# A change to a kernel

A Trainium2 kernel in raw Bass. Each change is traced through the code before it is run; then its result is given, and at the end why.

## The inputs

From the reference program:

~~~python
D_MODEL = 1024
BATCH = 1
SEQ = 256
DEPTH = 1
CHUNK = 64
Q_BLOCK = 128
N_MEM = 256
EPS = 1e-6
SB_HD = 128
SB_HEADS = D_MODEL // SB_HD
SB_W = SB_HEADS * SB_HD
ML_HEADS = 4
ML_HD = D_MODEL // ML_HEADS
ML_W = ML_HEADS * ML_HD
X_HEADS = 4
X_HD = D_MODEL // X_HEADS
X_W = X_HEADS * X_HD
CONV_W = 4
D_FF = 4 * D_MODEL
N_BRANCH = 3
IN_SIZES = (SB_W, SB_W, SB_W, ML_W, ML_W, ML_W, ML_W, ML_HEADS, ML_HEADS, X_W, N_BRANCH * D_MODEL)
IN_SPLITS = tuple(int(v) for v in np.cumsum(IN_SIZES)[:-1])
N_IN = int(sum(IN_SIZES))
HEAD_DIM = 64
N_ATT_HEADS = 12
ATT_WIDTH = N_ATT_HEADS * HEAD_DIM
DILATED_PATTERNS = ((128, 1), (512, 4), (2048, 16))
ATT_BLOCK = 128
SSM_EXPAND = 2
SSM_INNER = SSM_EXPAND * D_MODEL
SSM_HEAD_DIM = 64
SSM_HEADS = SSM_INNER // SSM_HEAD_DIM
SSM_GROUPS = 8
SSM_STATE = 128
SSM_CONV = 4
SSM_CHUNK = 128
CONV_DIM = SSM_INNER + 2 * SSM_GROUPS * SSM_STATE
FFN_HIDDEN = 4 * D_MODEL
N_BRANCHES = 2
IN_PROJ_WIDTH = sum(IN_SPLITS_2)
def setup_inputs(seed=0):
    out = dict(first_inputs(seed))
    for name, value in second_inputs(seed + 1).items():
        if name != "x":
            out[name + "_2"] = value
    return out
def setup_inputs(seed=0):
    import zlib
    import numpy as np
    out = dict(_drawn_inputs(seed))
    spreads = {}
    factors = {'g_mix': 3.634,
     'b_gate': 8.0,
     'conv_b': 64.0,
     'ml_norm_g': 40.872,
     'g_mem': 8.0,
     'q_norm_g': 8.0,
     'k_norm_g': 8.0,
     'g_mlp': 8.453,
     'b_gate_2': 200.0,
     'conv_b_2': 200.0,
     'norm_mix_pre_w_2': 8.0,
     'dt_bias_2': 3.97,
     'd_skip_2': 64.0,
     'ssm_norm_w_2': 64.0,
     'norm_mix_post_w_2': 64.0,
     'norm_ffn_pre_w_2': 64.0,
     'norm_ffn_post_w_2': 64.0,
     'a_log_2': 3.349}
    for name, (base, spread) in spreads.items():
        noise = np.random.default_rng([zlib.crc32(name.encode()), seed]).standard_normal(out[name].shape)
        drawn = base * np.exp(spread * noise) if base else spread * noise
        out[name] = jnp.asarray(drawn.astype(out[name].dtype))
    for name, factor in factors.items():
        out[name] = (out[name] * factor).astype(out[name].dtype)
    return out
~~~

## The kernel

This version passes the check below. Parts that the changes do not touch are left out, as marked.

~~~python
import concourse.bass as bass
from concourse import mybir
from contextlib import ExitStack
FP32 = mybir.dt.float32
FP32R = mybir.dt.float32r
ALU = mybir.AluOpType
ACT = mybir.ActivationFunctionType
AXX = mybir.AxisListType.X
P = 128
T = 256
D = 1024
KT = D // P
CW = 256
EPS = 1e-6
SLOTS = 3
STAGES = (("cross", 12), ("stick", 12), ("mlstm", 16), ("gx", 8), ("gs", 8), ("gm", 8), ("out", 4), ("up", 16),
          ("down", 16), ("att", 9), ("ssm", 24), ("ga", 8), ("gq", 12), ("out2", 4), ("up2", 16), ("down2", 16))
def unit_tables():
# ... lines 19 to 25 stand in the diff
SBQ, SBK, SBV, MLQ, MLK, MLV, MLO, MLI = (n * D for n in range(8))
XQ = MLI + 8
GATE = XQ + D
AQ, AK, AV = 0, 768, 1536
SZ = 2304
SX = SZ + 2048
SB_ = SX + 2048
SC = SB_ + 1024
SDT = SC + 1024
GATE2 = SDT + 32
H0, M0, Y0 = 0, 8, 16
H2, M2 = M0, H0
YSB, YML, YX = Y0, Y0 + 8, Y0 + 16
YAT, YSS = Y0, Y0 + 6
U0 = 8
SQ = 4400
OPND = 40
TAB = 40 * KT + 20
PARAM_TILES = (
# ... lines 45 to 47 left out
    (("b_gate", 24), ("conv_b_2", 32), ("ssm_norm_w_2", 16), ("b_gate_2", 16), ("norm_mix_post_w_2", 8),
     ("norm_ffn_pre_w_2", 8)),
)
def param_columns():
    col = {}
    for t, tile in enumerate(PARAM_TILES):
        at = 0
        for name, rows in tile:
            col[name] = t * P + at
            at += rows
# ... lines 58 to 65 left out
def build(nc, a, out):
    ctx = ExitStack()
    with ctx:
        def sb(name, shape, dt=FP32):
            return ctx.enter_context(nc.sbuf_tensor(name, shape, dt))
        sems = {}
        def S(name):
            if name not in sems:
                sems[name] = ctx.enter_context(nc.semaphore(name))
            return sems[name]
        raw = sb("raw", [P, SLOTS, KT, CW])
        w_hi = sb("w_hi", [P, SLOTS, KT, CW], FP32R)
        w_lo = sb("w_lo", [P, SLOTS, KT, CW], FP32R)
        x_hl = sb("x_hl", [P, OPND, 2, T], FP32R)
        x_hi, x_lo = (x_hl[:, :, n, :] for n in range(2))
        res = sb("res", [P, KT, T])
        mix = sb("mix", [P, KT, T])
# ... lines 83 to 88 left out
        thin_hi, thin_lo = (x_hl[:, n].rearrange("p a b -> p (a b)")[:, 0:40 * KT] for n in (30, 31))
        small = sb("small", [P, 640])
        arena = sb("arena", [P, 7600])
        ps = ctx.enter_context(nc.psum_tensor("ps", [P, 8, 512], FP32))
        col = param_columns()
        def cells(at, *dims):
            n = 1
            for d in dims:
                n *= d
            v = arena[:, at:at + n]
            if len(dims) == 2:
                return v.rearrange("p (a b) -> p a b", a=dims[0])
            if len(dims) == 3:
                return v.rearrange("p (a b c) -> p a b c", a=dims[0], b=dims[1])
            return v
        def bank(b, *dims):
            v = ps[:, b, :]
# ... lines 106 to 110 left out
        def pc(name, k=0):
            return pcol[:, col[name] + k:col[name] + k + 1]
        def rows(t, at, n):
            return t[:, at:at + n, :]
        def need(eng, name, n):
            if n > 0:
                eng.wait_ge(S(name), n)
# ... lines 118 to 123 left out
        x_row = cells(7168, T)
        n_hi, n_lo = (x_hl[:, n:n + 2].rearrange("p a b c -> p (a b c)")[:, 0:768].rearrange("p (h c) -> p h c", h=2)
                      for n in (M0, M0 + 2))
        ones_r, later_r = (x_hi[:, M0 + 4, n * P:(n + 1) * P] for n in range(2))
# ... lines 128 to 132 left out
        def cols_of(w, k0, nk, at, n=CW):
            return w[k0 * P:(k0 + nk) * P, at:at + n].rearrange("(k p) n -> p k n", p=P)
        def halves(w, k0, at, nk=KT):
            h = nk // 2
            return [(cols_of(w, k0 + n, h, at), n, h, 0, CW) for n in (h, 0)]
        def load(eng, u, parts):
            s = u % SLOTS
            need(eng, f"w_split{s}", u // SLOTS)
# ... lines 141 to 143 left out
        def split_hi(act, u):
            s, n = u % SLOTS, u // SLOTS
            act.wait_ge(S(f"w_in{s}"), n * 32 + (32 if s == 2 else 0))
            need(act, f"unit{s}", n)
            nc.scalar.copy(w_hi[:, s], raw[:, s]).then_inc(S(f"w_hi{s}"), 1)
        def split_lo(dve, u):
            s = u % SLOTS
            dve.wait_ge(S(f"w_hi{s}"), u // SLOTS + 1)
            nc.vector.tensor_tensor(w_lo[:, s], raw[:, s], w_hi[:, s].bitcast(FP32), ALU.subtract)\
                .then_inc(S(f"w_split{s}"), 1)
        def finished(eng, u):
            eng.wait_ge(S(f"unit{u % SLOTS}"), u // SLOTS + 1)
        def evacuated(eng, u):
            eng.wait_ge(S(f"bank{u % SLOTS}"), BANKED[u] + 1)
        def taken(u):
            return S(f"bank{u % SLOTS}")
        def unit_bank(u):
            return bank(u % SLOTS, 2, CW)
        def products(pe, u, o, at, tok, nk=KT, out_=None, start=True, stop=True, lo=None, k0=0):
            s = u % SLOTS
            dst = unit_bank(u)[:, o] if out_ is None else out_
            for k in range(k0, nk):
                if lo is not None:
                    name, before, per = lo
                    pe.wait_ge(S(name), before + k // per + 1)
                for m, (wt, xt) in enumerate(((w_hi, x_hi), (w_hi, x_lo), (w_lo, x_hi))):
                    if tok:
                        l, r = xt[:, at + k, o * P:(o + 1) * P], wt[:, s, k, :]
                    else:
                        l, r = wt[:, s, k, o * P:(o + 1) * P], xt[:, at + k, :]
# ... lines 174 to 179 stand in the diff
                for m, (wt, xt) in enumerate(((thin_hi, x_hi), (thin_hi, x_lo), (thin_lo, x_hi))):
                    last = nc.tensor.matmul(dst, wt[:, c], xt[:, at + k, :], start=k == 0 and m == 0,
                                            stop=k == KT - 1 and m == 2)
            return last
        memt = cells(5120, KT, T)
        c_kq, c_v, c_sq, c_r, c_kqn, c_p, c_pT = (cells(0, 4, T), cells(1024, 2, T), cells(1536, 4, T), cells(2560, 2, T),
                                                  cells(3072, 4, T), cells(4096, 2, T), cells(4608, 2, T))
        g_out, g_arow, g_bsum, g_top, g_one = (cells(5120, 2, T)[0:4], *(cells(n, T)[0:4] for n in (5632, 5888, 6144, 6400)))
        g_lf, g_zf, g_zi = (cells(n, T)[0:4] for n in (6656, 6912, 7168))
        s_q, s_k, s_v, s_e, s_p, s_n, s_ls = (cells(0, 2, T), cells(512, 2, T), cells(1024, 2, T), cells(1536, 2, 384),
                                              cells(2304, 2, 384), cells(3072, 2, 384), cells(3840, 2, 384))
        m_qkp, m_cv, m_v, m_o = cells(4608, 4, 260), cells(5648, 4, T), cells(6672, 2, T), cells(0, 2, T)
# ... lines 192 to 197 stand in the diff
        d_xp, d_cv, d_z = cells(0, 4, 260), cells(1040, 4, T), cells(2064, 2, T)
        d_ab, d_cb, d_xd, d_ec, d_sq, d_r, d_y = (cells(3584, 4, T), cells(4624, 384), cells(5008, 2, T), cells(5520, 4, 384),
                                                  cells(2576, 2, T), cells(3088, T), cells(7056, 2, T))
        y_f, y_g, y_res = cells(0, 2, D), cells(2048, D), cells(4400, 2, D)
        y_sq = [cells(n, T) for n in (3072, 3328, 3584, 3840, 6448, 6704, 6960, 7216)]
        y_ss = small[:, 210:218].rearrange("p (t c) -> p t c", t=2)
        y_bias, y_rs = small[:, 218:220], small[:, 220:222]
        def y_bank(c, t):
            return bank(3 + c % 2 * 2 + t, T)
        def y_cols(c, n=CW):
            return slice(c * n, (c + 1) * n)
        def decay(j):
            return d_ec if j else rows(mix, 0, 6).rearrange("p a b -> p (a b)").rearrange("p (h c) -> p h c", h=4)
        def dt_columns():
            return ps[:, 7, T:T + P].rearrange("p (a b c) -> p a b c", a=2, b=2)
        def rs_row():
            return cells(4096, T)
# ... lines 215 to 218 left out
        def U(stage, i, n=0, per=1):
            return BASE[stage] + per * i + n
# ... lines 221 to 225 left out
        def _(sp):
            def quarters(dst, src, name):
                for n in (0, 4):
                    sp.dma_start(dst[:, n:n + 4], src[:, n:n + 4]).then_inc(S(f"{name}{n}"), 16)
            def gated(stage, w, wp, gate):
                for i in range(4):
                    load(sp, U(stage, i, 0, 2), halves(w, 0, i * CW + gate))
                    load(sp, U(stage, i, 1, 2), halves(wp, 0, i * CW))
            def plain(stage, w, n):
                for i in range(n):
                    load(sp, U(stage, i), halves(w, 0, i * CW))
            def deep(stage, w):
                for i in range(16):
                    load(sp, U(stage, i), halves(w, i % 4 * KT, i // 4 * CW))
# ... lines 240 to 260 left out
            gated("gx", w_in, a["w_x_proj"][0], GATE + 2 * D)
            gated("gs", w_in, a["w_sb_proj"][0], GATE)
            gated("gm", w_in, a["w_ml_proj"][0], GATE + D)
            plain("out", a["w_out"][0], 4)
            plain("up", a["w_ff1"][0], 16)
            deep("down", a["w_ff2"][0])
# ... lines 267 to 277 left out
            for i in range(4):
                load(sp, U("gq", i, 0, 3), halves(w_in2, 0, i * CW + GATE2 + D))
                for kb in range(2):
                    load(sp, U("gq", i, 1 + kb, 3), halves(a["w_ssm_proj_2"][0], kb * KT, i * CW))
# ... lines 282 to 290 left out
        def _(pool):
# ... lines 292 to 294 left out
            pool.dma_start(a["rows"][0:2, 0:4].rearrange("r h t -> h r t"), g_out).then_inc(S("thin_out"), 16)
            pool.wait_ge(S("thin_out"), 16)
            pool.wait_ge(S("y_lo"), 8)
# ... lines 298 to 301 left out
            def bias(j):
# ... lines 303 to 307 left out
            pool.dma_start(a["rows"][2], t_acs).then_inc(S("thin_out"), 16)
# ... lines 309 to 312 left out
            for j in range(8):
                pool.wait_ge(S("rnn_e"), j + 4)
                pool.dma_start(d_ab, a["rows"][2, 4 * j:4 * j + 4, :].partition_broadcast(P)).then_inc(S("rnn_bc"), 16)
# ... lines 316 to 318 left out
        def _(act):
            ahead = iter(range(len(FILLED)))
            chain = Chain(act, S("act_chain"))
# ... lines 322 to 327 left out
            def evac(u, dst, func=ACT.Copy):
                finished(act, u)
                A(dst, unit_bank(u), func).then_inc(taken(u), 1)
            def split():
                split_hi(act, next(ahead))
# ... lines 333 to 341 left out
            def early_hi(u):
                next(ahead)
                for n in (0, 4):
                    act.wait_ge(S(f"w_early{u}_{n}"), 16)
                    A(w_hi[:, u, n:n + 4], raw[:, u, n:n + 4], ACT.Copy)\
                        .then_inc(S(f"w_hi{u}_half" if n == 0 else f"w_hi{u}"), 1)
            def x_square(b):
                v = slice(2 * b, 2 * b + 2)
                A(mix[:, v], res[:, v], ACT.Square).then_inc(S("x_sq"), 1)
            def x_normed(b):
                act.wait_ge(S("x_n"), b + 1)
                A(rows(x_hi, H0 + 2 * b, 2), mix[:, 2 * b:2 * b + 2], ACT.Copy).then_inc(S("xn_hi"), 1)
# ... lines 354 to 358 left out
            for b in range(4):
# ... lines 360 to 362 left out
                last.then_inc(S("x_hi"), 1)
# ... lines 364 to 370 left out
            def cross_v(i):
# ... lines 372 to 377 left out
                last.then_inc(taken(u), 1)
# ... lines 379 to 389 left out
            def gate_logs():
# ... lines 391 to 393 left out
                A(g_lf, g_lf, ACT.Ln, bias=1.0).then_inc(S("thin_sp"), 1)
            def cross(i, j):
# ... lines 396 to 415 left out
                A(rows(x_hi, 2 * j + YX, 2), bank(6, 2, T), ACT.Copy).then_inc(S("y_hi"), 1)
                if i < 4:
                    cross_v(i)
                else:
                    evac(U("cross", i, 2, 3), s_v)
                    A(x_hi[:, M0 + 4], cst[:, P:3 * P], ACT.Copy).then_inc(S("sums_r"), 1)
            for i in range(1, 5):
                cross(i, i - 1)
            def stick_logs(j):
                act.wait_ge(S("s_z"), j + 1)
                A(s_e, ps[:, 3:5, 0:384], ACT.Abs, scale=P ** -0.5).then_inc(S("s_abs"), 1)
                act.wait_ge(S("s_abs"), j + 1)
                chain(A(s_e, s_e, ACT.Exp, scale=-1.0))
                A(s_p, s_e, ACT.Ln, bias=1.0).then_inc(S("s_sp"), 1)
# ... lines 430 to 435 left out
            def stick_out(j):
                act.wait_ge(S("s_y"), j + 1)
                A(rows(x_hi, 2 * j + YSB, 2), bank(7, 2, T), ACT.Copy).then_inc(S("y_hi"), 1)
# ... lines 439 to 447 left out
            def first_tap(pad, dst, name, tiles):
                for n in range(4):
                    last = A(dst[:, n], pad[:, n, 0:T], ACT.Identity, bias=pc("conv_b" + name, tiles[n]),
                             scale=pc("conv_w" + name, tiles[n]))
                return last
            def mlstm_tap(i):
                evacuated(act, U("mlstm", i, 0, 4))
                evacuated(act, U("mlstm", i, 1, 4))
                need(act, "rnn_s", i)
# ... lines 457 to 470 left out
            def mlstm_gate(j):
                evacuated(act, U("mlstm", j, 3, 4))
                A(m_o, m_o, ACT.Sigmoid).then_inc(S("m_o"), 1)
            def mlstm_out(j):
                act.wait_ge(S("rnn_y"), j + 1)
                A(rows(x_hi, 2 * j + YML, 2), m_hm, ACT.Copy).then_inc(S("y_hi"), 1)
# ... lines 477 to 508 left out
            def gate(u, k, n, b_gate):
                finished(act, u)
                act.wait_ge(S("p_used"), n + 1)
                for c in range(2):
                    last = A(gt[:, c], unit_bank(u)[:, c], ACT.Sigmoid, bias=pc(b_gate, k + c))
                last.then_inc(taken(u), 1)
            def mixed(i, n, at=M0):
                act.wait_ge(S("p_used"), n + 2)
                A(rows(x_hi, 2 * i + at, 2), rows(mix, 2 * i, 2), ACT.Copy).then_inc(S("mix_hi"), 1)
            def gated(stage, i, k, n, b_gate="b_gate"):
                split()
                gate(U(stage, i, 0, 2), 2 * i + k, n, b_gate)
                split()
            mlstm_exps(3)
            gated("gx", 0, 16, 0)
            gated("gx", 1, 16, 1)
            mlstm_square(3)
            gated("gx", 2, 16, 2)
            tables()
            mlstm_norm(3)
# ... lines 529 to 538 stand in the diff
                A(rows(cells(SQ, KT, T), at, 2), rows(src, at, 2), ACT.Square).then_inc(S("n_sq"), 1)
            def high(src, g, b, at=H0, name="n_hi"):
                for k in (2 * b, 2 * b + 1):
                    A(x_hi[:, at + k], src[:, k], ACT.Identity, scale=pc(g, k)).then_inc(S(name), 1)
            def inverse(n, power=-0.5):
                act.wait_ge(S("n_ss"), n + 1)
                chain(A(rs_row(), bank(7, T), ACT.Ln, bias=eps, scale=1.0 / D))
                A(rs_row(), rs_row(), ACT.Exp, scale=power).then_inc(S("n_r"), 1)
            for b in range(4):
                if b < 3:
                    split()
                evacuated(act, U("out", b))
                high(res, "g_mlp", b)
                squares(res, 2 * b)
            split()
# ... lines 554 to 559 left out
            def hidden(stage, c0, extra=None):
                for c in range(16):
                    u = U(stage, c)
                    f = cells(512 * (c % 2), 2, T)
                    finished(act, u)
                    A(f, unit_bank(u), ACT.Relu).then_inc(taken(u), 1)
                    split()
                    if extra is not None:
                        extra(c)
                    act.wait_ge(S("f_sq"), c + c0 + 1)
                    A(rows(x_hi, 2 * c + U0, 2), cells(1024 + 512 * (c % 2), 2, T), ACT.Copy).then_inc(S("f_hi"), 1)
            def deep(dst, done0, stop, g=None):
                for b in range(16):
                    if b < stop:
                        split()
                    if b % 4 == 3:
                        act.wait_ge(S(f"deep{b // 4 % 2}"), b // 8 + done0 + 2)
                        if g is not None:
                            high(dst, g, b // 4, H0, "b_hi")
                        squares(dst, b // 4 * 2)
# ... lines 580 to 583 left out
            for b in range(4):
                act.wait_ge(S("n_t"), b + 1)
                high(cells(2048, KT, T), "norm_mix_pre_w_2", b, H2)
            A(neg_a, a_log, ACT.Exp).then_inc(S("dt_a"), 1)
            A(thin_hi, tab[:, 0:40 * KT], ACT.Copy).then_inc(S("thin_hi"), 1)
            def step_sizes():
                act.wait_ge(S("thin_b"), 2)
                chain(A(t_sp, t_z, ACT.Abs))
                chain(A(t_sp, t_sp, ACT.Exp, scale=-1.0))
                A(t_sp, t_sp, ACT.Ln, bias=1.0).then_inc(S("thin_sp"), 1)
            def att_exps(j):
                act.wait_ge(S("soft_mx"), j + 5)
                for h in range(4):
                    for t, v in enumerate((slice(0, P), slice(P, 384))):
                        last = A(a_p[:, h, v], a_p[:, h, v], ACT.Exp, bias=ax[:, 4 * t + h:4 * t + h + 1],
                                 accum_out=ax[:, 8 + 4 * t + h:9 + 4 * t + h])
                last.then_inc(S("soft_p"), 1)
            def att_turned(j):
                act.wait_ge(S("soft_t"), j + 5)
                A(a_pT, ps[:, 3:7, 0:384], ACT.Copy).then_inc(S("soft_pt"), 1)
            def att_out(j):
                act.wait_ge(S("soft_y"), j + 5)
                A(rows(x_hi, 2 * j + YAT, 2), bank(7, 2, T), ACT.Copy).then_inc(S("y_hi"), 1)
# ... lines 607 to 618 left out
            def ssm_tap(i):
                evacuated(act, U("ssm", i, 0, 3))
                evacuated(act, U("ssm", i, 1, 3))
                need(act, "d_L", i)
# ... lines 623 to 628 left out
            def ssm_exponents(j):
                act.wait_ge(S("rnn_bc"), 16 * j + 80)
                act.wait_ge(S("rnn_num"), j + 4)
                for h in range(4):
                    for s, (lo, hi, at) in enumerate(((0, T, 0), (P, T, T))):
                        last = A(decay(j)[:, h, at:at + hi - lo], d_ab[:, h, lo:hi], ACT.Relu,
                                 bias=acs[:, s, 4 * j + h:4 * j + h + 1], scale=-1.0)
# ... lines 636 to 645 left out
            def ssm_out(j):
                act.wait_ge(S("rnn_y"), j + 5)
                A(rows(x_hi, 2 * j + YSS, 2), d_y, ACT.Copy).then_inc(S("y_hi"), 1)
# ... lines 649 to 680 left out
            gated("ga", 1, 0, 13, "b_gate_2")
            ssm_square(7)
            gated("ga", 2, 0, 14, "b_gate_2")
# ... lines 684 to 686 left out
            gated("ga", 3, 0, 15, "b_gate_2")
            for i in range(4):
                gate(U("gq", i, 0, 3), 2 * i + 8, 16 + i, "b_gate_2")
# ... lines 690 to 693 left out
            for b in range(4):
# ... lines 695 to 697 left out
                squares(mix, 2 * b)
# ... lines 699 to 706 left out
            def final_square(c, t):
                if t == 0:
                    finished(act, U("down2", 4 * c + 3))
# ... lines 710 to 717 left out
                        final_square(b // 4, t)
            act.wait_ge(S("y_bias"), 1)
            for t in range(2):
                final_square(3, t)
                act.wait_ge(S("y_sq"), 7 + t)
                chain(A(y_rs[:, t:t + 1], y_ss[:, t, 3:4], ACT.Ln, bias=y_bias[:, t:t + 1], scale=1.0 / D))
                A(y_rs[:, t:t + 1], y_rs[:, t:t + 1], ACT.Exp, scale=-0.5).then_inc(S("y_rs"), 1)
        @block.vector
        def _(dve):
            ahead = iter(range(len(FILLED)))
            chain = Chain(dve, S("dve_chain"))
            V = nc.vector
            tt, ts, stt = V.tensor_tensor, V.tensor_scalar, V.scalar_tensor_tensor
            def split():
                split_lo(dve, next(ahead))
# ... lines 733 to 738 stand in the diff
            def low(at, src, hi_name, n, lo_name, k=2):
                dve.wait_ge(S(hi_name), n)
                tt(rows(x_lo, at, k), src, rows(x_hi, at, k).bitcast(FP32), ALU.subtract).then_inc(S(lo_name), 1)
            for n, name in enumerate(("p_used", "q_proj", "deep0", "deep1")):
                V.memset(small[:, 200 + n:201 + n], 0.0).then_inc(S(name), 1)
            def mem_pair(b):
                dve.wait_ge(S("mem_sq"), b + 1)
                v = cells(2048, KT, T)
                tt(v[:, 2 * b], v[:, 2 * b], v[:, 2 * b + 1], ALU.add).then_inc(S("mem_pair"), 1)
            for b in range(4):
                v = slice(2 * b, 2 * b + 2)
                dve.wait_ge(S(f"mem_in{b // 2 * 4}"), 16)
                tt(cells(2048, KT, T)[:, v], memt[:, v], memt[:, v], ALU.mult).then_inc(S("mem_sq"), 1)
                if b:
                    mem_pair(b - 1)
            mem_pair(3)
            dve.wait_ge(S("pcol"), 16)
            for b in range(4):
                dve.wait_ge(S("mem_hi"), b + 1)
                for k in (2 * b, 2 * b + 1):
                    last = stt(x_lo[:, M0 + k], memt[:, k], pc("g_mem", k), x_hi[:, M0 + k].bitcast(FP32),
                               ALU.mult, ALU.subtract)
                last.then_inc(S("mem_lo"), 1)
            def early_lo(u):
                next(ahead)
                for n in (0, 4):
                    dve.wait_ge(S(f"w_hi{u}_half" if n == 0 else f"w_hi{u}"), 1)
                    tt(w_lo[:, u, n:n + 4], raw[:, u, n:n + 4], w_hi[:, u, n:n + 4].bitcast(FP32), ALU.subtract)\
                        .then_inc(S(f"w_lo{u}_half" if n == 0 else f"w_split{u}"), 1)
            early_lo(0)
            early_lo(1)
            for b in range(4):
                dve.wait_ge(S("x_hi"), b + 1)
                for k in (2 * b, 2 * b + 1):
                    last = stt(x_lo[:, YSB + k], res[:, k], pc("g_mix", k), x_hi[:, YSB + k].bitcast(FP32),
                               ALU.mult, ALU.subtract)
                last.then_inc(S("x_lo"), 1)
            def x_pair(b):
                dve.wait_ge(S("x_sq"), b + 1)
                tt(mix[:, 2 * b], mix[:, 2 * b], mix[:, 2 * b + 1], ALU.add).then_inc(S("x_pair"), 1)
            def x_normed(b):
                for k in (2 * b, 2 * b + 1):
                    last = stt(mix[:, k], res[:, k], pc("g_mix", k), x_row, ALU.mult, ALU.mult)
                last.then_inc(S("x_n"), 1)
            def cross_q(i):
                u = cross_units(i)[1]
                finished(dve, u)
                tt(c_kq[:, 2:4], unit_bank(u), bc(x_row, 2), ALU.mult).then_inc(taken(u), 1)
            def cross_k(i):
# ... lines 788 to 790 left out
                finished(dve, u)
                if i == 0:
                    tt(c_kq[:, 0], unit_bank(u)[:, 0], mem_row, ALU.mult)
                    tt(c_kq[:, 1], bank(3, T), mem_row, ALU.mult).then_inc(taken(u), 1)
                else:
                    tt(c_kq[:, 0:2], unit_bank(u), bc(mem_row, 2), ALU.mult).then_inc(taken(u), 1)
            cross_k(0)
            dve.wait_ge(S("mem_ct"), 1)
            V.tensor_copy(mem_col, bank(5, 2, P)[:, :, 0:1].rearrange("p a b -> p (a b)")).then_inc(S("mem_col"), 1)
# ... lines 800 to 810 left out
            def gate_inputs():
                dve.wait_ge(S("thin_z"), 1)
                ts(g_zi, bank(7, 2, T)[0:4, 0], b_i, None, ALU.add)
                ts(g_zf, bank(7, 2, T)[0:4, 1], b_f, None, ALU.add).then_inc(S("thin_b"), 1)
                dve.wait_ge(S("thin_b"), 1)
            def gate_rows():
                chain(V.memset(g_one, 1.0))
                dve.wait_ge(S("thin_sp"), 1)
                chain(stt(g_lf, g_zf, 0.0, g_lf, ALU.min, ALU.subtract))
                chain(V.tensor_tensor_scan(g_bsum, g_one, g_lf, 0.0, ALU.mult, ALU.add))
                chain(tt(g_arow, g_zi, g_bsum, ALU.subtract))
# ... lines 822 to 824 left out
            def cross_pair(j, n):
                dve.wait_ge(S("c_sq"), 2 * j + n + 1)
                tt(c_sq[:, 2 * n], c_sq[:, 2 * n], c_sq[:, 2 * n + 1], ALU.add).then_inc(S("c_pair"), 1)
            cross_pair(0, 0)
            def cross(i, j):
# ... lines 830 to 861 left out
                V.tensor_copy(c_pT, bank(5, 2, T)).then_inc(S("soft_pt"), 1)
# ... lines 863 to 870 left out
                if i == 4:
                    dve.wait_ge(S("thin_ct"), 1)
                    V.tensor_copy(acol, bank(7, 2, 4)).then_inc(S("thin_col"), 1)
# ... lines 874 to 890 left out
            def stick_later(j):
                dve.wait_ge(S("s_lt"), j + 1)
                tt(s_ls, s_ls, ps[:, 5:7, 0:384], ALU.subtract).then_inc(S("s_la"), 1)
# ... lines 894 to 905 left out
            def conv(pad, dst, name, tiles, stride):
                for m in range(1, 4):
                    if m > 1:
                        chain(last)
                    for n in range(4):
                        last = stt(dst[:, n], pad[:, n, m:m + T], pc("conv_w" + name, tiles[n] + stride * m),
                                   dst[:, n], ALU.mult, ALU.add)
# ... lines 913 to 916 left out
            def mlstm_weights(j):
                dve.wait_ge(S("rnn_bc"), 16 * j + 16)
                for s, (lo, hi, at) in enumerate(((0, T, 0), (P, T, T))):
                    last = ts(m_w[:, at:at + hi - lo], m_bc[:, 0, lo:hi], acol[:, s, j:j + 1], 0.0, ALU.add, ALU.min)
                last.then_inc(S("m_w0"), 1)
                dve.wait_ge(S("rnn_w"), j + 1)
                chain(tt(diagonals(m_w, 1), diagonals(m_w, 1), diagonals(incl3, 1), ALU.mult))
# ... lines 924 to 926 left out
            def mlstm_divide(j):
                dve.wait_ge(S("m_den"), j + 1)
                dve.wait_ge(S("rnn_e"), j + 1)
                chain(stt(m_r, bank(4, T), -1.0, m_e, ALU.mult, ALU.max))
                chain(tt(m_r, m_r, bank(4, T), ALU.max))
                chain(V.reciprocal(m_r, m_r))
                dve.wait_ge(S("rnn_num"), j + 1)
                tt(m_hm, bank(5, 2, T), bc(m_r, 2), ALU.mult).then_inc(S("rnn_hm"), 1)
            def mlstm_scale(j):
                dve.wait_ge(S("rnn_r"), j + 1)
                for c in range(2):
                    last = stt(m_hm[:, c], m_hm[:, c], pc("ml_norm_g", 2 * j + c), m_r, ALU.mult, ALU.mult)
                chain(last)
            def mlstm_gate(j):
                dve.wait_ge(S("m_o"), j + 1)
                tt(m_hm, m_hm, m_o, ALU.mult).then_inc(S("rnn_y"), 1)
                low(2 * j + YML, m_hm, "y_hi", j + 9, "y_lo")
            split()
            dve.wait_ge(S("thin_out"), 16)
            V.memset(m_qkp[:, :, 0:3], 0.0).then_inc(S("m_pad"), 1)
# ... lines 947 to 952 left out
            low(6 + YSB, bank(7, 2, T), "y_hi", 8, "y_lo")
# ... lines 954 to 967 left out
            def gated(stage, i, first, n=None, splits=2):
                for _ in range(splits):
                    split()
                u = U(stage, i, 1, 2)
                dst = rows(mix, 2 * i, 2)
                evacuated(dve, u - 1)
                finished(dve, u)
                tt(gt, gt, unit_bank(u), ALU.mult).then_inc(taken(u), 1)
                evacuated(dve, u)
                if first:
                    V.tensor_copy(dst, gt).then_inc(S("p_used"), 1)
                else:
                    tt(dst, dst, gt, ALU.add).then_inc(S("p_used"), 1)
                if n is not None:
                    low(2 * i + M0, dst, "mix_hi", n, "mix_lo")
            mlstm_weights(3)
            gated("gx", 0, True)
            mlstm_scores(3)
            gated("gx", 1, True)
            mlstm_divide(3)
            gated("gx", 2, True)
# ... lines 989 to 998 stand in the diff
                    stt(x_lo[:, at + k], src[:, k], pc(g, k), x_hi[:, at + k].bitcast(FP32),
                        ALU.mult, ALU.subtract).then_inc(S(names[1]), 1)
            def pair(n, b):
                sq = cells(SQ, KT, T)
                dve.wait_ge(S("n_sq"), 4 * n + b + 1)
                tt(sq[:, 2 * b], sq[:, 2 * b], sq[:, 2 * b + 1], ALU.add).then_inc(S("n_pair"), 1)
            def four(stage, dst, add, n, g=None):
                for b in range(4):
                    u = U(stage, b)
                    if b < 3:
                        split()
                    finished(dve, u)
                    d = dst[:, 2 * b:2 * b + 2]
                    halves_of = ((d, unit_bank(u)),) if b else ((d[:, 0], unit_bank(u)[:, 0]), (d[:, 1], bank(5, T)))
                    for v, o in halves_of:
                        last = tt(v, v, o, ALU.add) if add else V.tensor_copy(v, o)
                    last.then_inc(taken(u), 1)
                    if g is not None:
                        lower(dst, g, b, 0)
                    pair(n, b)
            def scaled(n, src, b):
                if b == 0:
                    dve.wait_ge(S("n_r"), n + 1)
                v = slice(2 * b, 2 * b + 2)
                tt(cells(2048, KT, T)[:, v], src[:, v], bc(rs_row(), 2), ALU.mult).then_inc(S("n_t"), 1)
            def added(g, b, before):
                dve.wait_ge(S("n_t"), before + b + 1)
                for k in (2 * b, 2 * b + 1):
                    last = stt(res[:, k], cells(2048, KT, T)[:, k], pc(g, k), res[:, k], ALU.mult, ALU.add)
# ... lines 1028 to 1030 left out
            def hidden(stage, c0):
                for c in range(16):
                    u = U(stage, c)
                    f, q = cells(512 * (c % 2), 2, T), cells(1024 + 512 * (c % 2), 2, T)
                    evacuated(dve, u)
                    chain(tt(q, f, bc(rs_row(), 2), ALU.mult))
                    tt(q, q, f, ALU.mult).then_inc(S("f_sq"), 1)
                    split()
                    low(2 * c + U0, q, "f_hi", c + c0 + 1, "f_lo")
            def deep(stage, dst, add, n, stop, g=None):
                for b in range(16):
                    if b < stop:
                        split()
                    if b % 4 == 3:
                        c = b // 4
                        finished(dve, U(stage, b))
                        d, v = rows(dst, 2 * c, 2), ps[:, 3 + c % 2 * 2:5 + c % 2 * 2, 0:T]
                        last = tt(d, d, v, ALU.add) if add else V.tensor_copy(d, v)
                        last.then_inc(S(f"deep{c % 2}"), 1)
                        if g is not None:
                            lower(dst, g, c, 0, H0, ("b_hi", "b_lo"))
# ... lines 1052 to 1054 left out
            deep("down", res, True, 1, 16, "norm_mix_pre_w_2")
            split()
            nt = cells(2048, KT, T)
# ... lines 1058 to 1062 left out
            chain(V.memset(t_one, 1.0))
            dve.wait_ge(S("dt_a"), 1)
            chain(ts(neg_a, neg_a, -1.0, None, ALU.mult))
            dve.wait_ge(S("thin_hi"), 2)
            tt(thin_lo, tab[:, 0:40 * KT], thin_hi.bitcast(FP32), ALU.subtract).then_inc(S("thin_lo"), 1)
            def step_sizes():
                dve.wait_ge(S("thin_z"), 2)
                ts(t_z, bank(7, T)[0:32], dtb, None, ALU.add).then_inc(S("thin_b"), 1)
                dve.wait_ge(S("thin_b"), 2)
                dve.wait_ge(S("thin_sp"), 2)
                chain(stt(t_dt, t_z, 0.0, t_sp, ALU.max, ALU.add))
                chain(ts(t_la, t_dt, neg_a, None, ALU.mult))
                V.tensor_tensor_scan(t_acs, t_one, t_la, 0.0, ALU.mult, ALU.add).then_inc(S("thin_rows"), 1)
            def step_columns():
                dve.wait_ge(S("thin_ct"), 2)
                V.tensor_copy(dtc, dt_columns()[:, 0])
                V.tensor_copy(acs, dt_columns()[:, 1]).then_inc(S("thin_col"), 1)
            def att_logits(j):
                dve.wait_ge(S("a_bias"), 16 * j + 16)
                dve.wait_ge(S("soft_lg"), j + 5)
                stt(a_p, ps[:, 3:7, 0:384], 0.125, a_bias, ALU.mult, ALU.add).then_inc(S("a_b"), 1)
                dve.wait_ge(S("a_b"), j + 1)
                V.tensor_reduce(ax[:, 0:4], a_p[:, :, 0:P], AXX, ALU.max, negate=True)
                V.tensor_reduce(ax[:, 4:8], a_p[:, :, P:384], AXX, ALU.max, negate=True).then_inc(S("soft_mx"), 1)
# ... lines 1087 to 1095 left out
            for n, dst in enumerate((a_q, a_k)):
                u = U("att", 0, n, 3)
                finished(dve, u)
                tt(dst, unit_bank(u), bc(rs_row(), 2), ALU.mult).then_inc(taken(u), 1)
# ... lines 1100 to 1125 left out
            def ssm_skip(j):
                if j:
                    dve.wait_ge(S("y_lo"), j + 15)
# ... lines 1129 to 1149 left out
            V.memset(d_xp[:, :, 0:3], 0.0).then_inc(S("m_pad"), 1)
# ... lines 1151 to 1176 left out
            gated("ga", 0, True, splits=0)
            gated("ga", 1, True)
            ssm_gate(7)
            gated("ga", 2, True)
            ssm_scale(7)
            ssm_low(7)
            gated("ga", 3, True)
            for i in range(4):
                for _ in range(3):
                    split()
                evacuated(dve, U("gq", i, 0, 3))
                finished(dve, U("gq", i, 2, 3))
                tt(gt, gt, ps[:, 3:5, 0:T], ALU.mult).then_inc(S("q_proj"), 1)
                dve.wait_ge(S("q_proj"), i + 2)
                dst = rows(mix, 2 * i, 2)
                tt(dst, dst, gt, ALU.add).then_inc(S("p_used"), 1)
                low(2 * i + M2, dst, "mix_hi", i + 5, "mix_lo")
            four("out2", mix, False, 2)
            scaled(2, mix, 0)
            for b in range(4):
                if b < 3:
                    scaled(2, mix, b + 1)
# ... lines 1199 to 1207 left out
            def final_out(c):
# ... lines 1209 to 1211 left out
                finished(dve, U("down2", 4 * c + 3))
# ... lines 1213 to 1215 left out
            for b in range(16):
                if b < 14:
                    split()
                if b == 13:
                    dve.wait_ge(S("y_sq"), 6)
                    chain(V.tensor_reduce(y_bias, y_ss[:, :, 0:3], AXX, ALU.add))
                    ts(y_bias, y_bias, 1.0 / D, EPS, ALU.mult, ALU.add).then_inc(S("y_bias"), 1)
# ... lines 1223 to 1226 left out
            for t in range(2):
                dve.wait_ge(S("y_rs"), t + 1)
                for h in range(2):
                    v = y_cols(h, 512)
                    stt(y_f[:, t, v], y_f[:, t, v], y_rs[:, t:t + 1], y_res[:, t, v], ALU.mult, ALU.add)\
                        .then_inc(S("y_ready"), 1)
        @block.tensor
        def _(pe):
            FP, TOK = False, True
            def mm(o, l, r, start=True, stop=True):
                return nc.tensor.matmul(o, l, r, start=start, stop=stop)
            def tr(o, i):
                return nc.tensor.transpose(o, i, ident[0:i.shape[0], 0:i.shape[0]])
            def begin(u):
                need(pe, f"bank{u % SLOTS}", BANKED[u])
                pe.wait_ge(S(f"w_split{u % SLOTS}"), u // SLOTS + 1)
            def half(u, o, at, tok=FP, nk=KT, lo=None):
# ... lines 1244 to 1249 stand in the diff
                half(u, 0, at, tok, nk, lo)
                half(u, 1, at, tok, nk)
            def unit_late(u, at, lo):
                begin(u)
                for k0, nk in ((0, 6), (6, KT)):
                    for o, dst in enumerate((unit_bank(u)[:, 0], bank(5, T))):
                        last = products(pe, u, o, at, FP, nk, out_=dst, stop=nk == KT, lo=lo, k0=k0)
                last.then_inc(S(f"unit{u % SLOTS}"), 1)
            def early(u, o, at, tok, kind, hi, lo):
                dst = bank(3, T) if u == 0 and o else unit_bank(u)[:, o]
                cols = slice(o * P, (o + 1) * P)
                wt, xt = ((w_hi, x_hi), (w_hi, x_lo), (w_lo, x_hi))[kind]
                for k in range(KT):
                    if kind == 1:
                        pe.wait_ge(S(lo), k // 2 + 1)
                    else:
                        name = ("w_hi", None, "w_lo")[kind]
                        if kind == 0:
                            pe.wait_ge(S(hi), k // 2 + 1)
                            pe.wait_ge(S(f"w_hi{u}_half" if k < 4 and u < 2 else f"w_hi{u}"), 1)
                        else:
                            pe.wait_ge(S(f"w_lo{u}_half" if k < 4 and u < 2 else f"w_split{u}"), 1)
                    if tok:
                        l, r = xt[:, at + k, cols], wt[:, u, k, :]
                    else:
                        l, r = wt[:, u, k, cols], xt[:, at + k, :]
                    last = nc.tensor.matmul(dst, l, r, start=kind == 0 and k == 0, stop=kind == 2 and k == KT - 1)
# ... lines 1277 to 1280 left out
            for b in range(4):
                pe.wait_ge(S("mem_pair"), b + 1)
                last = mm(bank(6, T), ones, cells(2048, KT, T)[:, 2 * b], b == 0, b == 3)
            last.then_inc(S("mem_ss"), 1)
            k, q, v = cross_units(0)
            for kind in range(3):
                for o in range(2):
                    last = early(k, o, M0, FP, kind, "mem_hi", "mem_lo")
            last.then_inc(S(f"unit{k}"), 1)
            for kind in range(3):
                early(v, 0, M0, TOK, kind, "mem_hi", "mem_lo")
# ... lines 1292 to 1296 left out
            for kind in range(3):
                last = early(v, 1, M0, TOK, kind, "mem_hi", "mem_lo")
            last.then_inc(S(f"unit{v}"), 1)
            for kind in range(3):
                early(q, 0, YSB, FP, kind, "x_hi", "x_lo")
            for b in range(4):
                pe.wait_ge(S("x_pair"), b + 1)
                last = mm(bank(7, T), ones, mix[:, 2 * b], b == 0, b == 3)
            last.then_inc(S("x_ss"), 1)
            for kind in range(3):
                last = early(q, 1, YSB, FP, kind, "x_hi", "x_lo")
            last.then_inc(S(f"unit{q}"), 1)
            def gate_sums():
                pe.wait_ge(S("tab"), 16)
                pe.wait_ge(S("thin_lo"), 1)
                for part in range(2):
                    last = thin_products(bank(7, 2, T)[0:4, part], 4 * part, 4, H0)
# ... lines 1314 to 1387 left out
            for i in range(1, 4):
                q, k, v = (U("stick", i, n, 3) for n in range(3))
                half(q, 0, H0)
                stick_logits(i - 1)
                half(q, 1, H0)
                unit(k, H0)
                stick_sums(i - 1)
                unit(v, H0, TOK)
# ... lines 1396 to 1418 left out
            half(q, 0, H0)
            stick_logits(3)
            half(q, 1, H0)
            unit(k, H0)
            stick_sums(3)
            unit(v, H0, TOK)
            stick_values(3)
            unit(o, H0)
            for i in range(1, 4):
                q, k, v, o = (U("mlstm", i, n, 4) for n in range(4))
                unit(q, H0)
                mlstm_scores(i - 1)
                unit(k, H0)
                half(v, 0, H0, TOK)
                mlstm_values(i - 1)
                half(v, 1, H0, TOK)
                half(o, 0, H0)
                mlstm_sums(i - 1)
                half(o, 1, H0)
            def gated(stage, i, at, nk=KT, h=H0):
                unit(U(stage, i, 0, 2), h)
                unit(U(stage, i, 1, 2), at, FP, nk)
            pe.wait_ge(S("y_lo"), 4)
            gated("gx", 0, YX)
            mlstm_scores(3)
            gated("gx", 1, YX)
            mlstm_values(3)
            gated("gx", 2, YX)
# ... lines 1447 to 1457 stand in the diff
                if b == 3:
                    last.then_inc(S("n_ss"), 1)
            def deep(stage, done0, tok=FP):
                for b in range(16):
                    u, c = U(stage, b), b // 4
                    begin(u)
                    pe.wait_ge(S("f_lo"), 8 * done0 + 4 * (b % 4 + 1))
                    if b % 4 == 0:
                        pe.wait_ge(S(f"deep{c % 2}"), c // 2 + done0 + 1)
                        if tok and c > 1:
                            pe.wait_ge(S("y_sq"), 2 * (c - 2) + 2)
                    for o in range(2):
                        last = products(pe, u, o, U0 + KT * (b % 4), tok, out_=bank(3 + c % 2 * 2 + o, T),
                                        start=b % 4 == 0, stop=b % 4 == 3)
                    last.then_inc(S(f"unit{u % SLOTS}"), 1)
            unit_late(U("out", 0), M0, ("mix_lo", 0, 2))
            unit(U("out", 1), M0)
            norm(0, 0)
            unit(U("out", 2), M0)
            norm(0, 1)
            unit(U("out", 3), M0)
            half(U("up", 0), 0, H0, lo=("n_lo", 0, 1))
            norm(0, 2)
            half(U("up", 0), 1, H0)
            norm(0, 3)
            for i in range(1, 16):
                unit(U("up", i), H0)
            deep("down", 0)
# ... lines 1486 to 1494 left out
            def head(h):
                return slice(64 * (h % 2), 64 * (h % 2) + 64), h // 2
# ... lines 1497 to 1519 left out
            half(q, 0, H0, lo=("b_lo", 0, 1))
            for b in range(4):
                norm(1, b)
            half(q, 1, H0)
            unit(k, H0)
            half(v, 0, H2, TOK, lo=("n_lo", KT, 1))
            step_sizes()
            half(v, 1, H2, TOK)
            for i in (1, 2):
# ... lines 1529 to 1534 left out
                unit(k, H2)
# ... lines 1536 to 1579 left out
            pe.wait_ge(S("y_lo"), 15)
# ... lines 1581 to 1591 left out
            pe.wait_ge(S("y_lo"), 23)
            for i in range(4):
                unit(U("gq", i, 0, 3), H2)
                pe.wait_ge(S("q_proj"), i + 1)
                for kb in range(2):
# ... lines 1597 to 1600 left out
                    last.then_inc(S(f"unit{u % SLOTS}"), 1)
# ... lines 1602 to 1628 left out
def constants():
# ... lines 1630 to 1638 left out
    bias = -slopes[:, None, None].astype(np.float64) * np.maximum(dist, 0) + count
    bias = np.concatenate([bias[:, :P, :P], bias[:, P:, :]], 2)
# ... lines 1641 to 1648 left out
    for name, at in param_columns().items():
# ... lines 1650 to 1662 left out
def kernel(**inputs):
# ... lines 1664 to 1676 left out
    a["rows"] = nc.dram_tensor("rows", (3, 32, T), FP32, kind="Internal").ap()
# ... lines 1678 to 1681 left out
~~~

## The check

Each version is built for the chip and then run in the instruction-level simulator with its race detector on. The run must end, and the outputs must be finite and agree with the reference within bounds. A version can fail by a data race, a semaphore race, a deadlock, NaN or inf, wrong values, a read of memory that it has not written, or a refusal by the build. The simulator fills memory that was never written with NaN and refuses most reads of bytes that still belong to an earlier tile. The race detector takes semaphore waits and drains, with what follows from them, as order. Queue order serves between TensorE's matmuls and transposes, except in the row-tile case below; on another engine it does not order a compute instruction's write after an earlier compute instruction's read, whatever the distance. It also counts as data races, when nothing orders them, two engines on one PSUM bank and 32-partition quadrant, reads included; two matmuls from different row tiles of one tiling mode into one bank and quadrant; and two Pool instructions in which different Q7 cores both read or both write the same 16 partitions, the cores being counted from each operand's start partition. A wait on an engine's compute instruction covers its earlier compute instructions. Most reads of SBUF or PSUM bytes last written under another tensor's name are refused, padding included.

## Change 1, to the kernel above

~~~diff
--- before.py
+++ after.py
@@ -19,7 +19,7 @@
     base, filled = {}, []
     for name, n in STAGES:
         base[name] = len(filled)
-        filled += [not (name.startswith("down") or name == "gq" and k % 3) for k in range(n)]
+        filled += [not (name.startswith("down") or name in ("gs", "gm") or name == "gq" and k % 3) for k in range(n)]
     before = [sum(filled[v] for v in range(u % SLOTS, u, SLOTS)) for u in range(len(filled))]
     return base, filled, before
 BASE, FILLED, BANKED = unit_tables()
@@ -174,6 +174,20 @@
                     last = nc.tensor.matmul(dst, l, r, start=start and k == 0 and m == 0,
                                             stop=stop and k == nk - 1 and m == 2)
             return last
+        def pair_products(u, o, at, dst, start=True, stop=True, ks=range(KT)):
+            s, cols = u % SLOTS, slice(o * P, (o + 1) * P)
+            for k in ks:
+                nc.tensor.matmul(dst, w_hi[:, s, k, cols], x_hl[:, at + k], start=start and k == 0, stop=False)
+            for k in ks:
+                last = nc.tensor.matmul(dst[:, 0], w_lo[:, s, k, cols], x_hi[:, at + k], start=False,
+                                        stop=stop and k == KT - 1)
+            return last
+        def out_banks(b):
+            return ps[:, 3:5] if b % 2 == 0 else ps[:, 5:7]
+        def stick_banks(n):
+            return ps[:, 5:7] if n else ps[:, 0:2]
+        def gate_banks(n):
+            return ps[:, 3:5] if n else ps[:, 5:7]
         def thin_products(dst, c0, n, at):
             for k in range(KT):
                 c = slice(k * 40 + c0, k * 40 + c0 + n)
@@ -192,6 +206,7 @@
         m_bc, m_w, m_sc, m_e, m_hm, m_sq, m_r = (cells(512, 2, T), cells(1024, 384), cells(1408, 384), cells(1792, T),
                                                  cells(2048, 2, T), cells(2560, 2, T), cells(3072, T))
         gt = cells(3344, 2, T)
+        gp = cells(0, 2, T)
         a_q, a_k, a_v, a_bias, a_p, a_pT = (cells(0, 2, T), cells(512, 2, T), cells(6144, 2, T), cells(1536, 4, 384),
                                             cells(3072, 4, 384), cells(4608, 4, 384))
         t_acs, t_dt, t_z, t_la, t_sp, t_one = (mix[0:32, n] for n in range(6))
@@ -529,10 +544,17 @@
             mlstm_gate(3)
             mlstm_out(3)
             gated("gx", 3, 16, 3)
+            def gated_pair(i, k, n):
+                split()
+                act.wait_ge(S("gate_sum"), n - 3)
+                for c in range(2):
+                    last = A(gt[:, c], gt[:, c], ACT.Sigmoid, bias=pc("b_gate", 2 * i + k + c))
+                last.then_inc(S("gate_open"), 1)
+                split()
             for i in range(4):
-                gated("gs", i, 0, 4 + i)
+                gated_pair(i, 0, 4 + i)
             for i in range(4):
-                gated("gm", i, 8, 8 + i)
+                gated_pair(i, 8, 8 + i)
                 mixed(i, 8 + i)
             tables()
             def squares(src, at):
@@ -733,6 +755,9 @@
             def evac(u, dst):
                 finished(dve, u)
                 V.tensor_copy(dst, unit_bank(u)).then_inc(taken(u), 1)
+            def evac_pair(u, dst, banks):
+                finished(dve, u)
+                V.tensor_reduce(dst, banks.rearrange("p o (a t) -> p o t a", a=2), AXX, ALU.add).then_inc(taken(u), 1)
             def bc(v, n, at=1):
                 v = v.unsqueeze(at)
                 return v.broadcast_to([*v.shape[:at], n, *v.shape[at + 1:]])
@@ -989,10 +1014,26 @@
             mlstm_scale(3)
             mlstm_gate(3)
             gated("gx", 3, True)
+            def sum_pair(u, dst, n):
+                finished(dve, u)
+                return V.tensor_reduce(dst, gate_banks(n).rearrange("p o (a t) -> p o t a", a=2), AXX, ALU.add)
+            def gated_pair(stage, i, n, lo=None):
+                u, v, dst = U(stage, i, 0, 2), U(stage, i, 1, 2), rows(mix, 2 * i, 2)
+                split()
+                dve.wait_ge(S("p_used"), n + 1)
+                sum_pair(u, gt, 0).then_inc(S("gate_sum"), 1)
+                split()
+                sum_pair(v, gp, 1).then_inc(S("proj_sum"), 1)
+                dve.wait_ge(S("proj_sum"), n - 3)
+                dve.wait_ge(S("gate_open"), n - 3)
+                chain(tt(gp, gp, gt, ALU.mult))
+                tt(dst, dst, gp, ALU.add).then_inc(S("p_used"), 1)
+                if lo is not None:
+                    low(2 * i + M0, dst, "mix_hi", lo, "mix_lo")
             for i in range(4):
-                gated("gs", i, False)
+                gated_pair("gs", i, 4 + i)
             for i in range(4):
-                gated("gm", i, False, i + 1)
+                gated_pair("gm", i, 8 + i, i + 1)
             def lower(src, g, b, splits, at=H0, names=("n_hi", "n_lo")):
                 for k in (2 * b, 2 * b + 1):
                     dve.wait_ge(S(names[0]), KT * splits + k + 1)
@@ -1244,6 +1285,12 @@
                 if o == 0:
                     begin(u)
                 last = products(pe, u, o, at, tok, nk, lo=lo)
+                if o == 1:
+                    last.then_inc(S(f"unit{u % SLOTS}"), 1)
+            def pair_half(u, o, at, banks):
+                if o == 0:
+                    begin(u)
+                last = pair_products(u, o, at, banks[:, o].rearrange("p (a b) -> p a b", a=2))
                 if o == 1:
                     last.then_inc(S(f"unit{u % SLOTS}"), 1)
             def unit(u, at, tok=FP, nk=KT, lo=None):
@@ -1447,11 +1494,18 @@
             mlstm_sums(3)
             gated("gx", 3, YX)
             pe.wait_ge(S("y_lo"), 8)
+            pe.wait_ge(S("y_lo"), 12)
+            def gated_pair(stage, i, at, n):
+                need(pe, "gate_sum", n)
+                for o in range(2):
+                    pair_half(U(stage, i, 0, 2), o, H0, gate_banks(0))
+                need(pe, "proj_sum", n)
+                for o in range(2):
+                    pair_half(U(stage, i, 1, 2), o, at, gate_banks(1))
             for i in range(4):
-                gated("gs", i, YSB)
-            pe.wait_ge(S("y_lo"), 12)
+                gated_pair("gs", i, YSB, i)
             for i in range(4):
-                gated("gm", i, YML)
+                gated_pair("gm", i, YML, 4 + i)
             def norm(n, b):
                 pe.wait_ge(S("n_pair"), 4 * n + b + 1)
                 last = mm(bank(7, T), ones, cells(SQ, KT, T)[:, 2 * b], b == 0, b == 3)
~~~

### Trace

1. The hunks, in order.
- `unit_tables`: "gs" and "gm" become unfilled, so `BANKED` no longer counts them.
- New helpers: `pair_products` (one 512-wide product of w_hi with both halves of x_hl, then w_lo on x_hi), `gate_banks(0)` = banks 5,6 and `gate_banks(1)` = banks 3,4. `out_banks`, `stick_banks` and `evac_pair` have no printed caller.
- `gp = cells(0, 2, T)`, arena 0 to 511.
- ACT `gated_pair`: sigmoid in place on `gt`; waits `gate_sum`, raises `gate_open`.
- DVE `sum_pair` and `gated_pair`: `gate_sum`, `proj_sum`, `p_used`.
- PE `pair_half` and `gated_pair`: waits on `gate_sum` and `proj_sum`; the wait on `y_lo` 12 moves ahead of "gs".

2. Bank counts. The removed `gate(...)` and `gated(...)` calls raised `taken(u)` once per gs and gm unit, 16 in all. The new ones raise none, and `FILLED` is False for those 16. `begin(u)` for gs, gm and out then asks only for earlier filled units in that slot, all raised by the gx code. This agrees.

3. Arithmetic of one pair. For o=0 of a gate, `banks[:, 0]` is bank 5, 512 fp32, viewed [128,2,256]. The moving operand `x_hl[:, at + k]` is [128,2,256], 512 columns, the limit for one matmul and exactly one 2 KiB bank. Only k=0 starts, clearing that bank's bits. The w_lo products add into `dst[:, 0]`, whose bits are set by then. The sum over a=2 gives hi·hi + lo·hi + hi·lo, the same three products as `products`. o=1 uses bank 6, so no group clears another's bits.

4. Operand legality. `tensor_reduce` has one PSUM input, viewed as p o t a with steps 512, 1, 256, and an fp32 output [128,2,256] in SBUF. VectorE may read PSUM, and only one tensor comes from there. x_hl and w_hi are both FP32R. No refusal is seen.

5. Is every x_hl half written before it is read? H0 served the earlier stages in both halves. YSB (rows 16 to 23) and YML (24 to 31) are covered by `pe.wait_ge(S("y_lo"), 12)`: four cross, four stick and four mlstm increments. The twelfth comes from DVE `mlstm_gate(3)`, issued before `gated("gx", 3, True)`, and needs nothing from gs. No cycle arises.

6. Are banks 3 to 6 free at the first pair? `need(pe, "gate_sum", 0)` waits for nothing. The last printed mlstm reads are `mlstm_divide(3)` (banks 4 and 5) and the norm path behind `rnn_r`. Both precede `low(2 * j + YML, m_hm, "y_hi", j + 9, "y_lo")` at j=3. The wait on 12 orders them; closed for the printed lines.

7. `gt` and `gp`. The p_used memset gives 1 and gx raises it to 5. Pair n=4 waits p_used >= 5, n=8 waits 9, n=11 waits 12, so the previous pair's reads of gt and gp are complete. ACT waits `gate_sum` n-3 (1, 5, 8) before its sigmoid; DVE waits `gate_open` and `proj_sum` n-3 before `chain(tt(gp, gp, gt, ALU.mult))`. gp lies on m_o, last read by DVE before `rnn_y`; the following wait on `y_hi` 12 comes from ACT after its wait on `rnn_y`, which orders that write after that read. Closed.

8. Can the three engines lock? Pair gs 0: PE issues the gate, then the projection, with no wait on `gate_sum` or `proj_sum`. DVE splits, sums the gate, then splits again; that second split waits for ACT's second split, which comes after the sigmoid, whose `gate_sum` is already raised. Then `proj_sum`. For gs 1 PE waits gate_sum 1 and proj_sum 1, both obtainable. At gm 3 the waits are 7 and 7. No cycle. `mixed(i, 8+i)` waits p_used 10+i, which pair n=8+i produces as n+2.

9. Reuse of banks inside the loop. A gate write of pair n waits gate_sum >= n, the read of pair n-1; the projection banks likewise with proj_sum. The loop is ordered.

10. Who uses banks 3 to 6 next? After gm 3, PE runs `unit_late(U("out", 0), M0, ("mix_lo", 0, 2))`, whose destinations are `unit_bank(u)[:, 0]` and `bank(5, T)`. Bank 5 is also gate bank o=0, which DVE reads in pair gm 3 as the eighth `gate_sum`. Does PE wait for that read?
- The projection of gm 3 does `need(pe, "proj_sum", 7)`, which is pair gm 2's sum. No PE wait asks for gate_sum 8 or proj_sum 8.
- `unit_late` takes k0=0, nk=6 first. For o=0, k=0..5 waits mix_lo >= 1,1,2,2,3,3. Then o=1 writes bank 5 with waits that stop at 3.
- mix_lo 3 comes from `low` in pair gm 2, ahead of gm 3's `sum_pair(u, gt, 0)` on DVE. mix_lo 4, which would cover it, is asked for only in the second pass (6, 8), after bank 5 has been written.

11. Could `begin(out 0)` cover it? Its bank wait counts only gx. Its `w_split` wait covers whatever DVE finished before that split. In gm 3 DVE runs split, `sum_pair(u)`, split, so only the second split would cover the read. Which split is out 0's? The last loop, `if b < 14: split()` over 16 down2 units, shows two units of lead there. Four ACT splits for the four out units, 16 for up and 16 for down keep a lead unchanged. With lead 2 on entry to gm 3, its two units are already split and the first split is out 0's, before the read; with lead 3 it fell in gm 2. Only a lead below two would cover it. The lines fixing the lead at gx are left out, but nothing printed suggests one.

12. Does anything else order the pair? PE's own later steps do not: a PE instruction following gm 3's matmuls says nothing about DVE's read. The PSUM page of the Trainium skill says a TensorE write and a VectorE read on one bank and quadrant at once collide, with no arbitration. In time, the gm 3 projection gives DVE a long window, so values may well be right, yet no semaphore stands between the read and the overwrite.

13. Other later users. `norm` uses bank 7. `deep` uses banks 3 to 6 after `f_lo`, long after proj_sum 8. Hidden's write to arena 0 follows the out stage, past mix_lo 4. These close.

14. Forecast: the single fault found is the bank 5 overwrite by out 0 (first pass, o=1) against DVE's gm 3 gate reduction, guarded only up to mix_lo 3. A data race on PSUM is expected, independent of timing. The remaining doubt is the split lead in the lines left out.

Verdict before the run: it fails with a data race (chance of passing: 13 in 100).

### Result

The version failed with a data race.

~~~text
PsumBankConflict: PSUM bank conflict (core 0): PE WRITE(ps) and the earlier DVE READ(ps) both use PSUM bank 5, partitions 0-31, and nothing orders them: the earlier instruction is DVE instruction #365 and engine PE is only synchronized with DVE instructions through #364.
Prior Instruction I-2898 : DVE TensorReduce wait:S[unit2]>=21 out=[dt.float32@arena_set+3344:[[7600, 128], [1, 512]]] in=[dt.float32@ps_set+2560:[[4096, 128], [512, 2], [1, 256], [256, 2]]] op=AluOpType.add axis=AxisListType.X  update:S[gate_sum]++1
Current Instruction I-7439 :  PE Matmult wait:S[mix_lo]>=1 out=[dt.float32@ps_set+2560:[[4096, 128], [1, 256]]] in=[dt.float32r@x_hl_set+4096:[[20480, 128], [1, 256]], dt.float32r@w_hi_set+2176:[[6144, 128], [1, 128]]] start_tensor_calc=True stop_tensor_calc=False tile_size=(128, 128) tile_position=(0, 0) 
~~~

## Trying a fix

Step 10 found it: `gate_banks(0)[:, 0]` is bank 5. DVE #365, waiting `unit2` >= 21 (unit 62, pair gm 3), raises the eighth `gate_sum`. PE's `mix_lo` >= 1 write is out 0, o=1, k=0, synchronized through #364. Before `unit_late`, PE must wait `gate_sum` 8.

~~~diff
--- before.py
+++ after.py
@@ -1525,4 +1525,5 @@
                                         start=b % 4 == 0, stop=b % 4 == 3)
                     last.then_inc(S(f"unit{u % SLOTS}"), 1)
+            pe.wait_ge(S("gate_sum"), 8)
             unit_late(U("out", 0), M0, ("mix_lo", 0, 2))
             unit(U("out", 1), M0)
~~~

Eight pairs raise `gate_sum` to 8, so the wait orders the last bank 5 read before out 0 writes there. That sum needs the gm 3 gate product, `p_used` 12 and the first split of gm 3, none of which needs out 0, so no lock is seen. Banks 3 and 4 are next written by `deep` after `f_lo`, past `proj_sum` 8. The remaining risk is a later fault in the lines left out. Chance of passing: 90 in 100.

The patched version passed the check.

The run confirms that the wait on `gate_sum` 8 removes the conflict and that no other fault or lock shows in the check; the patched version was not run on a chip. It cures the fault. Placed before the whole of `unit_late`, it gives up a possible overlap: the first-pass o=0 products go to `unit_bank(u)[:, 0]`, so they need not wait for the gate read.

## Why change 1 failed

The deciding rule is the check's: two engines on one PSUM bank and quadrant need an order, reads included. The PSUM page of the Trainium skill has hardware raise an error with no arbitration and return wrong reads, so a chip would be harmed whenever the two overlap; not run. The kernel before the change had no such reader: its gs and gm units went to banks 0 to 2 through `unit_bank`, guarded by `begin`.

The trace in hindsight. The forecast was right, and step 10 decided it.

Steps 2 and 11 misstate the bank wait as counting only gx units: `BANKED` sums every earlier filled unit in the slot, so cross, stick and mlstm units count too, and out 3 also counts out 0. None of these is a gs or gm unit, so the conclusions of both steps stand.

Step 11 rested on left-out lines: the split lead at gx was inferred as two from `if b < 14`. The message fits it, since synchronization stops just before the read, so out 0's split likely stood first in gm 3 and did not cover the sum. Step 6 closed only for printed lines; no conflict on entry was reported, and the patched version passes with that entry unchanged.

To carry over. When a stage moves to PSUM banks that a later stage also writes, check the last trip: loop waits on n leave the final read uncovered, so find what orders the next write after it.
